# A change to a kernel

A Trainium2 kernel in raw Bass. Each change is traced through the code before it is run; then its result is given, and at the end why.

## The inputs

From the reference program:

~~~python
D_MODEL = 1024
BATCH = 1
SEQ = 256
DEPTH = 2
A_WIDTH = D_MODEL // 2
A_GROUPS = 4
A_GROUP_CH = A_WIDTH // A_GROUPS
A_CHUNK = 128
B_HEAD_DIM = 64
B_HEADS = (D_MODEL // 2) // B_HEAD_DIM
B_WIDTH = B_HEADS * B_HEAD_DIM
MOBA_BLOCK = 256
MOBA_TOPK = 3
MOBA_Q_CHUNK = 8
C_HEAD_DIM = 64
C_HEADS = D_MODEL // C_HEAD_DIM
C_WIDTH = C_HEADS * C_HEAD_DIM
DILATED_CONFIGS = ((128, 1), (512, 4), (2048, 16))
DIL_BLOCK = 128
EVEN_IN = 3 * A_WIDTH + 4 * B_WIDTH
EVEN_MIX = A_WIDTH + B_WIDTH
ODD_IN = 4 * C_WIDTH
N_EVEN = (DEPTH + 1) // 2
N_ODD = DEPTH // 2
NORM_EPS = 1e-6
kernel_name = "hybrid_gmlp_moba_dilated_trunk"
_drawn_inputs = setup_inputs
def setup_inputs(seed: int = 0) -> dict:
    key = jax.random.key(seed)
    ks = jax.random.split(key, 11)
    f32 = jnp.float32
    nrm = jax.random.normal
    return {
        "x": nrm(ks[0], (BATCH, SEQ, D_MODEL), f32),
        "norm_g": 1.0 + 0.05 * nrm(ks[1], (DEPTH, D_MODEL), f32),
        "final_norm_g": 1.0 + 0.05 * nrm(ks[2], (D_MODEL,), f32),
        "ab_w_in": nrm(ks[3], (N_EVEN, D_MODEL, EVEN_IN), f32) * D_MODEL ** -0.5,
        "ab_w_out": nrm(ks[4], (N_EVEN, EVEN_MIX, D_MODEL), f32) * EVEN_MIX ** -0.5,
        "gmlp_ln_g": 1.0 + 0.05 * nrm(ks[5], (N_EVEN, A_WIDTH), f32),
        "gmlp_ln_b": 0.02 * nrm(ks[6], (N_EVEN, A_WIDTH), f32),
        "gmlp_w_s": nrm(ks[7], (N_EVEN, A_GROUPS, A_CHUNK, A_CHUNK), f32) * A_CHUNK ** -0.5,
        "gmlp_b_s": 1.0 + 0.1 * nrm(ks[8], (N_EVEN, A_GROUPS, A_CHUNK), f32),
        "c_w_in": nrm(ks[9], (N_ODD, D_MODEL, ODD_IN), f32) * D_MODEL ** -0.5,
        "c_w_out": nrm(ks[10], (N_ODD, C_WIDTH, D_MODEL), f32) * C_WIDTH ** -0.5,
    }
def setup_inputs(seed=0):
    import zlib
    import numpy as np
    out = dict(_drawn_inputs(seed))
    spreads = {}
    factors = {'gmlp_ln_g': 6.24, 'gmlp_ln_b': 23.588, 'gmlp_b_s': 3.219}
    for name, (base, spread) in spreads.items():
        noise = np.random.default_rng([zlib.crc32(name.encode()), seed]).standard_normal(out[name].shape)
        drawn = base * np.exp(spread * noise) if base else spread * noise
        out[name] = __import__('jax').numpy.asarray(drawn.astype(out[name].dtype))
    for name, factor in factors.items():
        out[name] = (out[name] * factor).astype(out[name].dtype)
    return out
~~~

## The kernel

This version passes the check below. Parts that the changes do not touch are left out, as marked.

~~~python
import math
from contextlib import ExitStack
import concourse.bass as bass
from concourse import mybir
from concourse.alu_op_type import AluOpType as ALU
P = 128
SEQ = 256
TILES = SEQ // P
D = 1024
CHUNKS = D // P
BLOCK = 512
HALF_CHUNKS = CHUNKS // 2
HEAD = 64
EVEN_HEADS = 8
ODD_HEADS = 16
HEADS_OF_SET = 8
GROUPS = 4
EPS = 1e-6
SCALE = HEAD ** -0.5
MASKED = -1e30
GELU_C = math.sqrt(2.0 / math.pi)
GELU_A = 0.044715
RAW_SLOTS = 3
SPLIT_SLOTS = 9
SOON, AHEAD, RATE, MOST_TURNS, LAG = 4, 13, 2.0, 5.0, 2
HEADS_AT = (
    ((10, 14, 19, 23),
     (7, 9, 10, 12, 14, 17, 19, 21),
     (3, 3, 6, 9, 10, 12, 13, 17)),
    ((9, 13, 15, 20),
     (5, 7, 9, 10, 13, 14, 15, 18),
     (3, 4, 6, 7, 10, 10, 13, 14)),
    ((8, 11, 14, 21),
     (4, 5, 8, 9, 11, 12, 14, 17),
     (3, 3, 4, 4, 9, 9, 13, 14)),
)
EVEN_AT = (
    (8, ("gelu_inner", 3)), (9, ("gelu_outer", 3)), (10, ("layer_norm", 0)), (13, ("layer_norm", 1)),
    (20, ("mix", 0)), (26, ("mix", 1)), (24, ("gating", 0)), (29, ("y_pair", 0)), (29, ("y_pair", 1)),
    (25, ("gelu_inner", 5)), (27, ("gelu_outer", 5)), (27, ("mix_u", 0)), (30, ("mix_u", 1)),
    (37, ("gating", 1)), (43, ("y_pair", 2)), (44, ("y_pair", 3)),
)
NORM_AT = (
    (-13, ("residual", 0, 0)), (-10, ("residual", 0, 1)), (-6, ("scale", 0)), (-3, ("hidden", 0)),
    (-2, ("residual", 1, 0)), (4, ("residual", 1, 1)), (5, ("scale", 1)), (12, ("hidden", 1)),
)
ODD_AT = (
    (1, ("gating", 2)), (4, ("y_pair", 4)), (7, ("y_pair", 5)), (19, ("gating", 3)), (21, ("y_pair", 6)),
    (22, ("y_pair", 7)),
)
END_AT = (
    (12, ("residual", 2, 0)), (11, ("residual", 2, 1)), (7, ("scale", 2)), (9, ("residual", 3, 0)),
)
ROWS_AT, WINDOWS_AT = (3, -1)
WARM = 9
def plan():
    halves, groups, items = [], [], []
    def whole(matrix, column, kind, place):
        g = len(groups)
        groups.append((kind, place))
        for part in range(2):
            h = len(halves)
            halves.append((matrix, part * HALF_CHUNKS, column))
            items.extend((g, h, q, None) for q in range(2))
    def output(matrix, parts):
        g = len(groups)
        groups.extend([("residual", 0), ("residual", 1)])
        for part in parts:
            h = len(halves)
            halves.extend((matrix, part * HALF_CHUNKS, c * BLOCK) for c in range(2))
            for tile in range(TILES):
                items.extend((g + tile, h + c, q, c) for c in range(2) for q in range(2))
    u, v, ga, q, k, vv, gb = (i * BLOCK for i in range(7))
    whole("even_in", vv, "value", 0)
    whole("even_in", q, "query", 0)
    whole("even_in", k, "key", 0)
    whole("even_in", v, "gelu", 1)
    whole("even_in", gb, "gate", 1)
    whole("even_in", u, "gelu", 0)
    whole("even_in", ga, "gate", 0)
    output("even_out", (1, 0))
    g, h = len(groups), len(halves)
    groups.extend([("value_tile", 0), ("value_tile", 1)])
    halves.extend(("odd_in", part * HALF_CHUNKS, 2 * D + c * BLOCK) for c in range(2) for part in range(2))
    for tile in range(TILES):
        items.extend((g + tile, h + i, q, i // 2) for i in range(4) for q in range(2))
    for c in range(2):
        whole("odd_in", c * BLOCK, "query", c)
        whole("odd_in", D + c * BLOCK, "key", c)
    for c in range(2):
        whole("odd_in", 3 * D + c * BLOCK, "gate", c)
    output("odd_out", (0, 1))
    return halves, groups, items
HALVES, GROUPS_OF_BANKS, ITEMS = plan()
FIRST_ODD = GROUPS_OF_BANKS.index(("value_tile", 0))
LAST_ITEM_OF_GROUP = {item[0]: n for n, item in enumerate(ITEMS)}
LAST_ITEM_OF_QUARTER = {2 * item[1] + item[2]: n for n, item in enumerate(ITEMS)}
VALUE_KINDS = ("value", "value_tile")
SPLIT_KINDS = ("query", "key")
def steps():
    out = []
    for quarter in range(4):
        chunks = (2 * quarter, 2 * quarter + 1)
        if quarter < 2:
            for chunk in chunks:
                out += [("turned_x", chunk), ("first_round", chunk), ("first_rest", chunk)]
        else:
            out += [("turned_x", chunk) for chunk in chunks] + [("round", quarter), ("rest", quarter)]
    split = 4
# ... lines 110 to 113 left out
    def at(position, *what):
        extra.setdefault(position, []).extend(what)
    def heads(heads_set, start):
        for stage, places in zip(("values", "transpose", "scores"), HEADS_AT[heads_set]):
            for n, place in enumerate(places):
                at(start + place, (stage, heads_set * len(places) + n))
# ... lines 120 to 139 left out
    for n, item in enumerate(ITEMS):
        if n >= 2:
            turns = min(turns + (RATE if item[3] is None else RATE / 2), MOST_TURNS)
        for half in range(2):
            while half == 0 and n >= 2 and split < 2 * len(HALVES):
# ... lines 145 to 171 left out
def count_of_kind(kinds, group):
    return sum(k in kinds for k, _ in GROUPS_OF_BANKS[: group + 1])
def build(nc, x, x_turned, final_norm_g, ab_w_in, ab_w_out, gmlp_ln_g, gmlp_ln_b, gmlp_w_s, gmlp_b_s,
# ... lines 175 to 178 left out
    ACT = mybir.ActivationFunctionType
# ... lines 180 to 183 left out
    N_HEADS = EVEN_HEADS + ODD_HEADS
    ctx = ExitStack()
    with ctx:
        def sb(name, shape, dtype=fp32):
            return ctx.enter_context(nc.sbuf_tensor(name, shape, dtype))
        def sem(name):
            return ctx.enter_context(nc.semaphore(name))
# ... lines 191 to 197 left out
        ones = sb("ones", [P, P])
        hnT_hi = sb("hnT_hi", [P, CHUNKS, SEQ], fp32r)
        hnT_lo = sb("hnT_lo", [P, CHUNKS, SEQ], fp32r)
        yT_hi = sb("yT_hi", [P, CHUNKS, SEQ], fp32r)
        yT_lo = sb("yT_lo", [P, CHUNKS, SEQ], fp32r)
        q_own = sb("q_own", [P, HEADS_OF_SET, SEQ], fp32r)
        k_own = sb("k_own", [P, HEADS_OF_SET, SEQ], fp32r)
        k_low = sb("k_low", [P, HEADS_OF_SET, SEQ], fp32r)
        v = sb("v", [P, TILES, D])
        gate = sb("gate", [P, 2, TILES, BLOCK])
        y = sb("y", [P, TILES, D])
        tanh = sb("tanh", [P, TILES, BLOCK])
        probs = sb("probs", [P, 2, 3 * P])
        probsT = sb("probsT", [P, 2, 3 * P])
        least = sb("least", [P, N_HEADS, 2])
        den = sb("den", [P, N_HEADS, 2])
        rden = sb("rden", [P, N_HEADS, 2])
        mask_even = sb("mask_even", [P, 2 * P])
        mask_odd = sb("mask_odd", [P, 2 * P])
        ident = sb("ident", [P, P])
        bias_s = sb("bias_s", [P, GROUPS])
        sumsq = sb("sumsq", [P, 6, 2])
        rstd = sb("rstd", [P, 8])
        mean_square = sb("mean_square", [P, TILES])
        half_rstd = sb("half_rstd", [P, TILES])
        gelu_rstd = sb("gelu_rstd", [P, TILES])
        quarter_rstd2 = sb("quarter_rstd2", [P, TILES])
        ln_eps = sb("ln_eps", [P, TILES])
        power = sb("power", [P, 1])
        gain_of = sb("gain_of", [P, 2 * CHUNKS])
        moments = sb("moments", [P, TILES, nc.vector.BN_STATS_DIM])
        meanvar = sb("meanvar", [P, TILES, nc.vector.BN_AGGR_DIM])
        gain = gate[:, 0, :, :].rearrange("p a b -> p (a b)")
        xT = y[:].rearrange("p t c -> p (t c)").rearrange("p (k s) -> p k s", s=SEQ)
        first_x = hn[:, 1, 0:2 * CHUNKS + SEQ]
        first_gain, xT_0 = hn[:, 1, 0:2 * CHUNKS], hn[:, 1, 2 * CHUNKS:2 * CHUNKS + SEQ]
        rest_of_x = x_turned[:, 2 * CHUNKS:].rearrange("p (k s) -> p k s", s=SEQ)
        wsT = hn[:, 0, 0:BLOCK].rearrange("p (b t) -> p b t", t=P)
        q_stack = (yT_hi, yT_hi, q_own)
        k_twice = (yT_lo, yT_lo, k_own)
        ln_g, ln_b = v[:, 0, BLOCK:D], v[:, 1, BLOCK:D]
        rel4 = gate[:, 0, 0, 0:2 * P].bitcast(int32)
        rel16 = gate[:, 0, 0, 2 * P:4 * P].bitcast(int32)
        rel_i = gate[:, 1, 0, 0:2 * P].bitcast(int32)
        n_held = gate[:, 1, 1, 0:2 * P]
        part_a = gate[:, 0, 1, 0:2 * P]
        part_b = gate[:, 0, 1, 2 * P:4 * P]
        in_window = gate[:, 1, 1, 2 * P:4 * P]
        banks = [ctx.enter_context(nc.psum_tensor(f"products{i}", [P, BLOCK], fp32)) for i in range(4)]
        score_banks = [ctx.enter_context(nc.psum_tensor(f"scores{i}", [P, BLOCK], fp32)) for i in range(2)]
        turn_bank = ctx.enter_context(nc.psum_tensor("turned", [P, BLOCK], fp32))
        value_bank = ctx.enter_context(nc.psum_tensor("attended", [P, BLOCK], fp32))
        w_loaded = [sem(f"w_loaded{i}") for i in range(RAW_SLOTS)]
        x_loaded = [sem(f"x_loaded{i}") for i in range(TILES)]
        gains_kept = sem("gains_kept")
        xT_loaded = [sem(f"xT_loaded{i}") for i in range(5)]
        xT_hi, xT_lo = sem("xT_hi"), sem("xT_lo")
        first_hi, first_lo = sem("first_hi"), sem("first_lo")
        first_squares = sem("first_squares")
        rstd_parts = sem("rstd_parts")
        ones_ready = sem("ones_ready")
        rows_turned, rows_ready = sem("rows_turned"), sem("rows_ready")
        heads_scaled = sem("heads_scaled")
        final_gain_loaded = sem("final_gain_loaded")
        ws_loaded, ln_loaded, bias_loaded = sem("ws_loaded"), sem("ln_loaded"), sem("bias_loaded")
        stored = sem("stored")
        hi_ready, lo_ready = sem("hi_ready"), sem("lo_ready")
        products_done = sem("products_done")
        act_emptied, dve_emptied = sem("act_emptied"), sem("dve_emptied")
        heads_high, heads_low = sem("heads_high"), sem("heads_low")
        low_cleared = sem("low_cleared")
        keys_twice = [sem(f"keys_twice{i}") for i in range(2)]
        const_pool = sem("const_pool")
        iota_ready, mask_count = sem("iota_ready"), sem("mask_count")
        mask_built = sem("mask_built")
        ws_masked = sem("ws_masked")
        squares, with_eps, rstd_ready = sem("squares"), sem("with_eps"), sem("rstd_ready")
        with_gain, final_act = sem("with_gain"), sem("final_act")
        w_first = [sem(f"w_first{i}") for i in range(4)]
        added, scaled = sem("added"), sem("scaled")
        hidden_turned, hidden_hi, hidden_ready = sem("hidden_turned"), sem("hidden_hi"), sem("hidden_ready")
        scores_done, masked, probs_ready = sem("scores_done"), sem("masked"), sem("probs_ready")
        probs_turned, probsT_ready = sem("probs_turned"), sem("probsT_ready")
        values_done, inverted, attended = sem("values_done"), sem("inverted"), sem("attended")
        squared, inner_ready = sem("squared"), sem("inner_ready")
        tanh_ready = sem("tanh_ready")
        stats, stats2, centred, v_normed = sem("stats"), sem("stats2"), sem("centred"), sem("v_normed")
        ln_plus = sem("ln_plus")
        mix_done, mixed = sem("mix_done"), sem("mixed")
        gated = sem("gated")
        y_turned, y_hi, y_lo = sem("y_turned"), sem("y_hi"), sem("y_lo")
        def pair(group):
            return banks[2 * (group % 2)], banks[2 * (group % 2) + 1]
        def wait_emptied(engine, group):
            if GROUPS_OF_BANKS[group][0] in VALUE_KINDS:
                engine.wait_ge(act_emptied, count_of_kind(VALUE_KINDS, group))
            elif GROUPS_OF_BANKS[group][0] in SPLIT_KINDS:
                engine.wait_ge(heads_low, 2 * count_of_kind(SPLIT_KINDS, group))
            elif GROUPS_OF_BANKS[group][0] == "residual":
                engine.wait_ge(added, 2 * count_of_kind(("residual",), group))
            else:
                engine.wait_ge(dve_emptied, count_of_kind(("gate", "gelu"), group))
        def dve_emptied_before(group):
            return count_of_kind(("gate", "gelu"), group - 1)
        def tanh_writes_before(group):
            return TILES * dve_emptied_before(group)
        def value_column(head):
            return HEAD * (head if head < EVEN_HEADS else head - EVEN_HEADS)
        def rows_of(side):
            return slice(side * HEAD, (side + 1) * HEAD)
        def split_source(group):
            return (tanh[:, 0, :], tanh[:, 1, :]) if set_of_heads(group) == 0 else pair(group)
        def set_of_heads(group):
            return count_of_kind(SPLIT_KINDS, group - 1) // 2
        def heads_of(bank, side):
            return slice(4 * bank + side, 4 * bank + side + 3, 2)
        def y_place(n):
            first = (4, 6, 0, 2)[n] if n < HALF_CHUNKS else 2 * (n - HALF_CHUNKS)
            return first, (turn_bank if n in (1, 3, 7) else value_bank)
        block = ctx.enter_context(nc.Block())
        @block.sync
        def _(sp):
            for n, (matrix, chunk, column) in enumerate(HALVES):
# ... lines 321 to 324 left out
                if n == 0:
# ... lines 326 to 328 left out
                    sp.dma_start(w_raw[:, 0, 3], rows[:, 3]).then_inc(w_loaded[0], 16)
                    continue
                if n == 1:
                    sp.dma_start(w_raw[:, 1, 0:2], rows[:, 0:2]).then_inc(w_first[2], 16)
                    sp.dma_start(xT[:, 6:8], rest_of_x[:, 6:8]).then_inc(xT_loaded[4], 16)
                    sp.dma_start(w_raw[:, 1, 2:4], rows[:, 2:4]).then_inc(w_loaded[1], 16)
                    continue
                sp.dma_start(w_raw[:, n % RAW_SLOTS], rows).then_inc(w_loaded[n % RAW_SLOTS], 16)
                if n == 2:
# ... lines 338 to 351 left out
        def _(pool):
# ... lines 353 to 367 left out
            def root_of_squares(n):
                first, second = sumsq[:, n, 0:1], sumsq[:, n, 1:2]
                nth = n - TILES
                pool.wait_ge(squares, 2 * nth + 1)
                nc.gpsimd.tensor_scalar(first, first, EPS, None, ALU.add).then_inc(with_eps, 1)
                pool.wait_ge(squares, 2 * nth + 2)
                pool.wait_ge(with_eps, 2 * nth + 1)
                nc.gpsimd.tensor_tensor(first, first, second, ALU.add).then_inc(with_eps, 1)
                pool.wait_ge(with_eps, 2 * nth + 2)
                nc.gpsimd.tensor_tensor(rstd[:, n:n + 1], first, power[:], ALU.pow).then_inc(rstd_ready, 1)
            def first_root():
                pool.wait_ge(first_squares, TILES)
                nc.gpsimd.tensor_scalar(mean_square[:], mean_square[:], EPS, None, ALU.add).then_inc(rstd_parts, 1)
                pool.wait_ge(rstd_parts, 1)
                nc.gpsimd.tensor_tensor(rstd[:, 0:TILES], mean_square[:], power[:].to_broadcast([P, TILES]),
                                        ALU.pow).then_inc(rstd_parts, 1)
                pool.wait_ge(rstd_parts, 2)
                nc.gpsimd.tensor_scalar(half_rstd[:], rstd[:, 0:TILES], 0.5, None, ALU.mult).then_inc(rstd_parts, 1)
                nc.gpsimd.tensor_scalar(gelu_rstd[:], rstd[:, 0:TILES], math.sqrt(GELU_C * GELU_A), None, ALU.mult)
                nc.gpsimd.tensor_scalar(ln_eps[:], mean_square[:], 4 * EPS, None, ALU.mult)
                pool.wait_ge(rstd_parts, 3)
                nc.gpsimd.tensor_tensor(quarter_rstd2[:], half_rstd[:], half_rstd[:], ALU.mult).then_inc(rstd_parts, 1)
            pool.wait_ge(xT_loaded[0], 16)
            nc.gpsimd.tensor_copy(gain_of[:], first_gain).then_inc(gains_kept, 1)
            def second_copy(heads_set, i):
                to = k_twice[heads_set]
                pool.wait_ge(heads_high, 4 * heads_set + 2 + i + 1)
                for side in range(2):
                    nc.gpsimd.tensor_copy(to[rows_of(1 - side), heads_of(i, side), :],
                                          to[rows_of(side), heads_of(i, side), :].bitcast(fp32)
                                          ).then_inc(keys_twice[i], 1)
                    pool.wait_ge(keys_twice[i], 2 * heads_set + side + 1)
            first_root()
            nc.gpsimd.memset(k_low[:].bitcast(fp32), 0.0).then_inc(low_cleared, 1)
            pool.wait_ge(ws_loaded, 16)
            nc.gpsimd.affine_select(out=wsT, in_=wsT, compare_op=ALU.is_ge, fill=0.0, base=0,
                                    pattern=[[0, GROUPS], [1, P]], channel_multiplier=-1).then_inc(ws_masked, 1)
            pool.wait_ge(mask_built, 1)
            nc.gpsimd.affine_select(out=mask_odd[:], in_=mask_odd[:], compare_op=ALU.is_ge, fill=MASKED,
                                    base=P, pattern=[[-1, 2 * P]], channel_multiplier=1).then_inc(mask_built, 1)
            for i in range(2):
                pool.wait_ge(mask_built, 2)
                second_copy(0, i)
            for t in range(TILES):
                pool.wait_ge(stats2, t + 1)
                nc.gpsimd.tensor_tensor(meanvar[:, t, 1:2], meanvar[:, t, 1:2], ln_eps[:, t:t + 1],
                                        ALU.add).then_inc(ln_plus, 1)
                pool.wait_ge(ln_plus, 2 * t + 1)
                nc.gpsimd.tensor_tensor(rstd[:, 6 + t:7 + t], meanvar[:, t, 1:2], power[:],
                                        ALU.pow).then_inc(ln_plus, 1)
            root_of_squares(2)
            root_of_squares(3)
            for group in (1, 2):
                for i in range(2):
                    second_copy(group, i)
            pool.wait_ge(gated, 3)
            pool.dma_start(gain, final_norm_g[None, :].partition_broadcast(P)).then_inc(final_gain_loaded, 16)
            root_of_squares(4)
            root_of_squares(5)
        @block.scalar
        def _(act):
            nc.scalar.dma_start(first_x, x_turned[:, 0:2 * CHUNKS + SEQ]).then_inc(xT_loaded[0], 16)
            nc.scalar.dma_start(xT[:, 1:2], rest_of_x[:, 1:2]).then_inc(xT_loaded[1], 16)
            nc.scalar.dma_start(xT[:, 2:4], rest_of_x[:, 2:4]).then_inc(xT_loaded[2], 16)
            nc.scalar.dma_start(xT[:, 4:6], rest_of_x[:, 4:6]).then_inc(xT_loaded[3], 16)
            act.wait_ge(const_pool, 1)
            nc.scalar.activation(rstd[:, 0:1], power[:], ACT.Tanh)
            def square_sum(n, c):
                t = n % TILES
                nc.scalar.activation(tanh[:, t, :], h[:, t, c * BLOCK:(c + 1) * BLOCK], ACT.Square,
                                     scale=D ** -0.5, accum_out=sumsq[:, n, c:c + 1]).then_inc(squares, 1)
            def hidden_high(t):
                act.wait_ge(gains_kept, 1)
                for i, bank in enumerate((score_banks, (turn_bank, value_bank))[t]):
                    act.wait_ge(hidden_turned, 2 * t + i + 1)
                    for c in range(4):
                        gain_col = CHUNKS + 4 * i + c
                        last = nc.scalar.mul(hnT_hi[:, 4 * i + c, t * P:(t + 1) * P], bank[:, c * P:(c + 1) * P],
                                             gain_of[:, gain_col:gain_col + 1])
                    last.then_inc(hidden_hi, 1)
            for step in order:
                what, n = step[0], step[1]
                if what == "turned_x":
                    act.wait_ge(xT_loaded[0], 16)
                    act.wait_ge(xT_loaded[(0, 1, 2, 2, 3, 3, 4, 4)[n]], 16)
                    nc.scalar.mul(hnT_hi[:, n, :], xT[:, n, :] if n else xT_0,
                                  first_gain[:, n:n + 1]).then_inc(xT_hi, 1)
                elif what == "squares":
                    whole = tanh[:].rearrange("p t c -> p (t c)")
                    for t in range(TILES):
                        act.wait_ge(x_loaded[t], 16)
                        if t:
                            act.wait_ge(first_squares, t)
                        nc.scalar.activation(whole, h[:, t, :], ACT.Square, scale=D ** -0.5,
                                             accum_out=mean_square[:, t:t + 1]).then_inc(first_squares, 1)
                elif what == "first_round":
                    act.wait_ge((w_first[0], w_first[1], w_first[3], w_loaded[0])[n], 16)
                    nc.scalar.copy(w_hi[:, n // 2, n % 2, :], w_raw[:, 0, n, :]).then_inc((first_hi, hi_ready)[n % 2], 1)
                elif what == "rows_copy":
                    act.wait_ge(rows_turned, 1)
                    nc.scalar.copy(rstd_rows[:], turn_bank[:, 0:SEQ]).then_inc(rows_ready, 1)
                elif what == "round":
                    half, quarter = n // 2, n % 2
                    if n == 2:
                        act.wait_ge(w_first[2], 16)
                    else:
                        act.wait_ge(w_loaded[half % RAW_SLOTS], 16 * (half // RAW_SLOTS + 1))
                    if n >= SPLIT_SLOTS:
                        act.wait_ge(products_done, LAST_ITEM_OF_QUARTER[n - SPLIT_SLOTS] + 1)
                    part = slice(2 * quarter, 2 * quarter + 2)
                    nc.scalar.copy(w_hi[:, n % SPLIT_SLOTS, :, :],
                                   w_raw[:, half % RAW_SLOTS, part, :]).then_inc(hi_ready, 1)
                elif what == "evacuate":
                    kind, place = GROUPS_OF_BANKS[n]
                    act.wait_ge(products_done, LAST_ITEM_OF_GROUP[n] + 1)
                    if kind in SPLIT_KINDS:
                        to = (q_stack if kind == "query" else k_twice)[set_of_heads(n)]
                        for i, bank in enumerate(split_source(n)):
                            if set_of_heads(n) == 0:
                                act.wait_ge(heads_scaled, 2 * count_of_kind(SPLIT_KINDS, n - 1) + i + 1)
                            for side in range(2):
                                rows = rows_of(side)
                                last = nc.scalar.copy(to[rows, heads_of(i, side), :],
                                                      bank[rows, :].rearrange("p (a b) -> p a b", b=SEQ))
                            last.then_inc(heads_high, 1)
                    elif kind == "value":
                        act.wait_ge(rstd_parts, 2)
                        for t, bank in enumerate(pair(n)):
                            last = nc.scalar.mul(v[:, t, 0:BLOCK], bank[:], rstd[:, t:t + 1])
                        last.then_inc(act_emptied, 1)
                    elif kind == "value_tile":
                        for c, bank in enumerate(pair(n)):
                            last = nc.scalar.mul(v[:, place, c * BLOCK:(c + 1) * BLOCK], bank[:], 0.5)
                        last.then_inc(act_emptied, 1)
                    elif kind == "gate":
                        if dve_emptied_before(n):
                            act.wait_ge(dve_emptied, dve_emptied_before(n))
                        for t, bank in enumerate(pair(n)):
                            half = half_rstd[:, t:t + 1] if n < FIRST_ODD else 0.5
                            if t == 0 and n < FIRST_ODD:
                                act.wait_ge(rstd_parts, 4)
                            nc.scalar.activation(tanh[:, t, :], bank[:], ACT.Tanh, scale=half).then_inc(tanh_ready, 1)
                elif what == "gelu_inner":
                    act.wait_ge(products_done, LAST_ITEM_OF_GROUP[n] + 1)
                    if dve_emptied_before(n):
                        act.wait_ge(dve_emptied, dve_emptied_before(n))
                    act.wait_ge(rstd_parts, 4)
                    for t, bank in enumerate(pair(n)):
                        nc.scalar.activation(y[:, t, 0:BLOCK], bank[:], ACT.Square,
                                             scale=gelu_rstd[:, t:t + 1]).then_inc(squared, 1)
                elif what == "gelu_outer":
                    first = TILES * sum(k == "gelu" for k, _ in GROUPS_OF_BANKS[:n])
                    for t in range(TILES):
                        act.wait_ge(inner_ready, first + t + 1)
                        nc.scalar.activation(tanh[:, t, :], y[:, t, 0:BLOCK], ACT.Tanh,
                                             scale=rstd[:, t:t + 1]).then_inc(tanh_ready, 1)
                elif what == "scores":
                    act.wait_ge(masked, n + 1)
                    for t, (a, b) in enumerate(((0, P), (P, 3 * P))):
                        last = nc.scalar.activation(probs[:, n % 2, a:b], probs[:, n % 2, a:b], ACT.Exp,
# ... lines 528 to 530 left out
                elif what == "transpose":
                    act.wait_ge(probs_turned, n + 1)
                    if n >= 2:
                        act.wait_ge(values_done, n // 2)
                    nc.scalar.copy(probsT[:, n % 2, :], turn_bank[:, 0:3 * P]).then_inc(probsT_ready, 1)
                elif what == "y_pair":
                    act.wait_ge(y_turned, n + 1)
                    chunk, bank = y_place(n)
                    nc.scalar.copy(yT_hi[:, chunk:chunk + 2, :],
                                   bank[:].rearrange("p (a b) -> p a b", b=SEQ)).then_inc(y_hi, 1)
                elif what == "residual":
                    act.wait_ge(added, 2 * n + step[2] + 1)
                    if n or step[2]:
                        act.wait_ge(squares, 2 * n + step[2])
                    square_sum(n + 2, step[2])
                elif what == "hidden":
                    hidden_high(n)
                elif what == "scale" and n >= 2:
                    act.wait_ge(rstd_ready, n + 1)
                    act.wait_ge(with_gain, n - 1)
                    cols = hn[:, n % TILES, BLOCK:D]
                    nc.scalar.mul(cols, cols, rstd[:, n + 2:n + 3]).then_inc(final_act, 1)
        @block.vector
        def _(dve):
            def chain(instruction, semaphore, value):
                instruction.then_inc(semaphore, 1)
                dve.wait_ge(semaphore, value)
            def windows():
                dve.wait_ge(iota_ready, 2)
                nc.vector.tensor_scalar(rel4, rel_i, 3, None, ALU.bitwise_and)
                chain(nc.vector.tensor_scalar(rel16, rel_i, 15, None, ALU.bitwise_and), mask_count, 1)
                nc.vector.tensor_scalar(part_a, rel4, 0.0, None, ALU.is_equal)
                chain(nc.vector.tensor_scalar(part_b, rel16, 0.0, None, ALU.is_equal), mask_count, 2)
                chain(nc.vector.tensor_tensor(n_held, part_a, part_b, ALU.add), mask_count, 3)
                chain(nc.vector.tensor_tensor(n_held, n_held, in_window, ALU.add), mask_count, 4)
                nc.vector.tensor_scalar(part_a, n_held, 2.0, math.log(2.0) / SCALE, ALU.is_equal, ALU.mult)
                nc.vector.tensor_scalar(part_b, n_held, 3.0, math.log(3.0) / SCALE, ALU.is_equal, ALU.mult)
                chain(nc.vector.tensor_scalar(mask_odd[:], n_held, 0.5, MASKED, ALU.is_lt, ALU.mult), mask_count, 5)
                chain(nc.vector.tensor_tensor(mask_odd[:], mask_odd[:], part_a, ALU.add), mask_count, 6)
                nc.vector.tensor_tensor(mask_odd[:], mask_odd[:], part_b, ALU.add).then_inc(mask_built, 1)
            def scale_tile(n, times):
                t = n % TILES
                source = h
                if n >= 2 * TILES:
                    source = hn
                    dve.wait_ge(final_gain_loaded, 16)
                    for c in range(2):
                        cols = slice(c * BLOCK, (c + 1) * BLOCK)
                        last = nc.vector.tensor_tensor(hn[:, t, cols], h[:, t, cols], gain[:, cols], ALU.mult)
                    last.then_inc(with_gain, 1)
                    dve.wait_ge(with_gain, t + 1)
                dve.wait_ge(rstd_ready, n - 1)
                for c in range(times):
                    cols = slice(c * BLOCK, (c + 1) * BLOCK)
                    nc.vector.tensor_scalar(hn[:, t, cols], source[:, t, cols], rstd[:, n:n + 1], None,
                                            ALU.mult).then_inc(scaled, 1)
            def hidden_low(t):
                dve.wait_ge(gains_kept, 1)
                for i, bank in enumerate((score_banks, (turn_bank, value_bank))[t]):
                    dve.wait_ge(hidden_hi, 2 * t + i + 1)
                    for c in range(4):
                        gain_col = CHUNKS + 4 * i + c
                        place = (slice(None), 4 * i + c, slice(t * P, (t + 1) * P))
                        last = nc.vector.scalar_tensor_tensor(
                            out=hnT_lo[place], in0=bank[:, c * P:(c + 1) * P], scalar=gain_of[:, gain_col:gain_col + 1],
                            in1=hnT_hi[place].bitcast(fp32), op0=ALU.mult, op1=ALU.subtract)
                    last.then_inc(hidden_ready, 1)
            for step in order:
                what, n = step[0], step[1]
                if what == "rest":
                    half, quarter = n // 2, n % 2
                    dve.wait_ge(hi_ready, n + 1)
                    part = slice(2 * quarter, 2 * quarter + 2)
                    nc.vector.tensor_tensor(w_lo[:, n % SPLIT_SLOTS, :, :], w_raw[:, half % RAW_SLOTS, part, :],
                                            w_hi[:, n % SPLIT_SLOTS, :, :].bitcast(fp32),
                                            ALU.subtract).then_inc(lo_ready, 1)
                elif what == "first_rest":
                    dve.wait_ge((first_hi, hi_ready)[n % 2], n // 2 + 1)
                    nc.vector.tensor_tensor(w_lo[:, n // 2, n % 2, :], w_raw[:, 0, n, :],
                                            w_hi[:, n // 2, n % 2, :].bitcast(fp32),
                                            ALU.subtract).then_inc((first_lo, lo_ready)[n % 2], 1)
                elif what == "turned_x":
                    dve.wait_ge(xT_hi, n + 1)
                    nc.vector.scalar_tensor_tensor(
                        out=hnT_lo[:, n, :], in0=xT[:, n, :] if n else xT_0, scalar=first_gain[:, n:n + 1],
                        in1=hnT_hi[:, n, :].bitcast(fp32), op0=ALU.mult, op1=ALU.subtract).then_inc(xT_lo, 1)
                elif what == "evacuate" and GROUPS_OF_BANKS[n][0] in SPLIT_KINDS:
                    heads_set = set_of_heads(n)
                    banks_before = 2 * count_of_kind(SPLIT_KINDS, n - 1)
                    if heads_set == 0:
                        dve.wait_ge(products_done, LAST_ITEM_OF_GROUP[n] + 1)
                        dve.wait_ge(rows_ready, 1)
                        if banks_before:
                            dve.wait_ge(heads_high, banks_before)
                            dve.wait_ge(heads_low, banks_before)
                        for i, bank in enumerate(pair(n)):
                            nc.vector.tensor_tensor(
                                tanh[:, i, :].rearrange("p (a b) -> p a b", b=SEQ),
                                bank[:].rearrange("p (a b) -> p a b", b=SEQ),
                                rstd_rows[:].unsqueeze(1).to_broadcast([P, 2, SEQ]), ALU.mult).then_inc(heads_scaled, 1)
                    if GROUPS_OF_BANKS[n][0] == "key":
                        dve.wait_ge(low_cleared, 1)
                        if heads_set:
                            dve.wait_ge(scores_done, HEADS_OF_SET * heads_set)
                    for i, bank in enumerate(split_source(n)):
                        dve.wait_ge(heads_high, banks_before + i + 1)
                        for side in range(2):
                            rows, those = rows_of(side), heads_of(i, side)
                            if GROUPS_OF_BANKS[n][0] == "query":
                                high = q_stack[heads_set][rows, those, :]
                                to = q_stack[heads_set][rows_of(1 - side), those, :]
                            else:
                                high = k_twice[heads_set][rows, those, :]
                                to = k_low[rows, those, :]
                            last = nc.vector.tensor_tensor(to, bank[rows, :].rearrange("p (a b) -> p a b", b=SEQ),
                                                           high.bitcast(fp32), ALU.subtract)
                        last.then_inc(heads_low, 1)
                elif what == "evacuate" and GROUPS_OF_BANKS[n][0] == "gate":
                    for t, bank in enumerate(pair(n)):
                        dve.wait_ge(tanh_ready, tanh_writes_before(n) + t + 1)
                        last = nc.vector.scalar_tensor_tensor(
                            out=gate[:, GROUPS_OF_BANKS[n][1], t, :], in0=tanh[:, t, :], scalar=1.0, in1=bank[:],
                            op0=ALU.add, op1=ALU.mult)
                    last.then_inc(dve_emptied, 1)
                elif what == "gelu_inner":
                    first = TILES * sum(k == "gelu" for k, _ in GROUPS_OF_BANKS[:n])
                    for t, bank in enumerate(pair(n)):
                        dve.wait_ge(squared, first + t + 1)
                        nc.vector.scalar_tensor_tensor(out=y[:, t, 0:BLOCK], in0=y[:, t, 0:BLOCK], scalar=GELU_C,
                                                       in1=bank[:], op0=ALU.add, op1=ALU.mult
                                                       ).then_inc(inner_ready, 1)
                elif what == "gelu_outer":
                    place = GROUPS_OF_BANKS[n][1] * BLOCK
                    if place == 0:
                        dve.wait_ge(mix_done, TILES)
                    for t, bank in enumerate(pair(n)):
                        dve.wait_ge(tanh_ready, tanh_writes_before(n) + t + 1)
                        last = nc.vector.scalar_tensor_tensor(
                            out=hn[:, t, place:place + BLOCK], in0=tanh[:, t, :], scalar=1.0, in1=bank[:],
                            op0=ALU.add, op1=ALU.mult)
                    last.then_inc(dve_emptied, 1)
                elif what == "layer_norm":
# ... lines 673 to 678 left out
                    nc.vector.scalar_tensor_tensor(out=vt, in0=vt, scalar=meanvar[:, n, 0:1], in1=ln_g,
                                                   op0=ALU.subtract, op1=ALU.mult).then_inc(centred, 1)
                    dve.wait_ge(centred, n + 1)
                    dve.wait_ge(ln_plus, 2 * n + 2)
                    nc.vector.scalar_tensor_tensor(out=vt, in0=vt, scalar=rstd[:, 6 + n:7 + n], in1=ln_b,
                                                   op0=ALU.mult, op1=ALU.add).then_inc(v_normed, 1)
                elif what == "mix_u":
                    dve.wait_ge(mix_done, n + 1)
                    dve.wait_ge(bias_loaded, 16)
                    dve.wait_ge(dve_emptied, dve_emptied_before(5) + 1)
                    for g in range(GROUPS):
                        cols = slice(g * P, (g + 1) * P)
                        last = nc.vector.scalar_tensor_tensor(
                            out=y[:, n, cols], in0=score_banks[n][:, cols], scalar=bias_s[:, g:g + 1],
                            in1=hn[:, n, cols], op0=ALU.add, op1=ALU.mult)
                    last.then_inc(mixed, 1)
                elif what == "gating":
                    for t in range(TILES):
                        if n == 1:
                            dve.wait_ge(mixed, TILES)
                            dve.wait_ge(dve_emptied, dve_emptied_before(6) + 1)
                            last = nc.vector.scalar_tensor_tensor(
                                out=y[:, t, 0:BLOCK], in0=y[:, t, 0:BLOCK], scalar=quarter_rstd2[:, t:t + 1],
                                in1=gate[:, 0, t, :], op0=ALU.mult, op1=ALU.mult)
                        else:
                            c = {0: 1, 2: 0, 3: 1}[n]
# ... lines 705 to 707 left out
                            if n == 0:
                                last = nc.vector.scalar_tensor_tensor(
                                    out=y[:, t, cols], in0=y[:, t, cols], scalar=half_rstd[:, t:t + 1],
                                    in1=gate[:, c, t, :], op0=ALU.mult, op1=ALU.mult)
                            else:
                                last = nc.vector.tensor_tensor(y[:, t, cols], y[:, t, cols], gate[:, c, t, :], ALU.mult)
                    last.then_inc(gated, 1)
                elif what == "scores":
# ... lines 716 to 728 left out
                elif what == "values":
# ... lines 730 to 733 left out
                    nc.vector.tensor_tensor(
                        y[:, :, column:column + 2 * HEAD].rearrange("p t (a d) -> p a t d", a=2),
                        value_bank[:, 0:4 * HEAD].rearrange("p (a t d) -> p a t d", a=2, t=TILES),
                        rden[:, pair_of, :].unsqueeze(3).to_broadcast([P, 2, TILES, HEAD]),
                        ALU.mult).then_inc(attended, 1)
                elif what == "y_pair":
                    chunk, bank = y_place(n)
# ... lines 741 to 758 left out
        def _(pe):
            def turn(to, of):
                return nc.tensor.matmul(to, of, ident[:], is_transpose=True, start=True, stop=True)
            def hidden_turn(t):
                for i, bank in enumerate((score_banks, (turn_bank, value_bank))[t]):
                    pe.wait_ge(scaled, 2 * t + i + 1)
                    for c in range(4):
                        last = turn(bank[:, c * P:(c + 1) * P], hn[:, t, (4 * i + c) * P:(4 * i + c + 1) * P])
                    last.then_inc(hidden_turned, 1)
            pe.wait_ge(ones_ready, 1)
            for _ in range(WARM):
                nc.tensor.matmul(value_bank[:, 0:P], ones[:], ones[:], start=True, stop=True)
            started = set()
            pairs_valued = pairs_turned = 0
            for step in order:
                what, n = step[0], step[1]
                if what == "product":
# ... lines 776 to 779 left out
                    if half_item == 0:
# ... lines 781 to 789 left out
                        if kind == "value_tile":
                            pe.wait_ge(hidden_ready, 2 * place + (chunk0 > 0) + 1)
                    hi, lo = (yT_hi, yT_lo) if kind == "residual" else (hnT_hi, hnT_lo)
                    r = 2 * quarter + half_item
                    chunk = chunk0 + r
# ... lines 795 to 808 left out
                    else:
                        if side is None:
                            targets = [(t, pair(group)[t]) for t in range(TILES)]
                        else:
                            targets = [(place, pair(group)[side])]
                        if kind == "value":
# ... lines 815 to 817 left out
                            else:
                                pe.wait_ge(hi_ready, n + 1)
                            pe.wait_ge(xT_lo, chunk + 1)
                            for x_part in (hi, lo):
                                for t, to in targets:
# ... lines 823 to 829 left out
                            else:
                                continue
                            for c in (half_item,) if by_chunk else (0, 1):
                                for t, to in targets:
                                    last = nc.tensor.matmul(to[:], hi[:, chunk0 + 2 * quarter + c, t * P:(t + 1) * P],
                                                            w_lo[:, slot, c, :], start=False, stop=ends and c == 1)
                            if half_item == 1:
                                last.then_inc(products_done, 1)
                            continue
                        for t, to in targets:
                            rows = slice(t * P, (t + 1) * P)
# ... lines 841 to 922 left out
_NAMES = ("x", "x_turned", "final_norm_g", "ab_w_in", "ab_w_out", "gmlp_ln_g", "gmlp_ln_b", "gmlp_w_s",
          "gmlp_b_s", "c_w_in", "c_w_out")
def kernel(**inputs):
# ... lines 926 to 935 left out
    for name in _NAMES:
        a = np.ascontiguousarray(laid[name])
        arrays[f"in_{name}"] = a
        args.append(nc.dram_tensor(f"in_{name}", a.shape, mybir.dt.from_np(a.dtype), kind="ExternalInput").ap())
    out = nc.dram_tensor("out_0", (1, SEQ, D), mybir.dt.float32, kind="ExternalOutput").ap()
# ... lines 941 to 944 left out
~~~

## The check

Each version is built for the chip and then run in the instruction-level simulator with its race detector on. The run must end, and the outputs must be finite and agree with the reference within bounds. A version can fail by a data race, a semaphore race, a deadlock, NaN or inf, wrong values, a read of memory that it has not written, or a refusal by the build. The simulator fills memory that was never written with NaN and refuses most reads of bytes that still belong to an earlier tile.

## Change 1, to the kernel above

~~~diff
--- before.py
+++ after.py
@@ -52,7 +52,7 @@
     (12, ("residual", 2, 0)), (11, ("residual", 2, 1)), (7, ("scale", 2)), (9, ("residual", 3, 0)),
 )
 ROWS_AT, WINDOWS_AT = (3, -1)
-WARM = 9
+WARM = 8
 def plan():
     halves, groups, items = [], [], []
     def whole(matrix, column, kind, place):
@@ -251,7 +251,7 @@
         x_loaded = [sem(f"x_loaded{i}") for i in range(TILES)]
         gains_kept = sem("gains_kept")
         xT_loaded = [sem(f"xT_loaded{i}") for i in range(5)]
-        xT_hi, xT_lo = sem("xT_hi"), sem("xT_lo")
+        xT_first, xT_hi, xT_lo = sem("xT_first"), sem("xT_hi"), sem("xT_lo")
         first_hi, first_lo = sem("first_hi"), sem("first_lo")
         first_squares = sem("first_squares")
         rstd_parts = sem("rstd_parts")
@@ -448,10 +448,11 @@
             for step in order:
                 what, n = step[0], step[1]
                 if what == "turned_x":
+                    if n < 2:
+                        continue
                     act.wait_ge(xT_loaded[0], 16)
-                    act.wait_ge(xT_loaded[(0, 1, 2, 2, 3, 3, 4, 4)[n]], 16)
-                    nc.scalar.mul(hnT_hi[:, n, :], xT[:, n, :] if n else xT_0,
-                                  first_gain[:, n:n + 1]).then_inc(xT_hi, 1)
+                    act.wait_ge(xT_loaded[(2, 2, 3, 3, 4, 4)[n - 2]], 16)
+                    nc.scalar.mul(hnT_hi[:, n, :], xT[:, n, :], first_gain[:, n:n + 1]).then_inc(xT_hi, 1)
                 elif what == "squares":
                     whole = tanh[:].rearrange("p t c -> p (t c)")
                     for t in range(TILES):
@@ -610,7 +611,14 @@
                                             w_hi[:, n // 2, n % 2, :].bitcast(fp32),
                                             ALU.subtract).then_inc((first_lo, lo_ready)[n % 2], 1)
                 elif what == "turned_x":
-                    dve.wait_ge(xT_hi, n + 1)
+                    if n < 2:
+                        dve.wait_ge(xT_loaded[0], 16)
+                        dve.wait_ge(xT_loaded[n], 16)
+                        nc.vector.tensor_scalar(hnT_hi[:, n, :], xT[:, n, :] if n else xT_0, first_gain[:, n:n + 1],
+                                                None, ALU.mult).then_inc(xT_first, 1)
+                        dve.wait_ge(xT_first, n + 1)
+                    else:
+                        dve.wait_ge(xT_hi, n - 1)
                     nc.vector.scalar_tensor_tensor(
                         out=hnT_lo[:, n, :], in0=xT[:, n, :] if n else xT_0, scalar=first_gain[:, n:n + 1],
                         in1=hnT_hi[:, n, :].bitcast(fp32), op0=ALU.mult, op1=ALU.subtract).then_inc(xT_lo, 1)
~~~

### Trace

1. The diff, hunk by hunk.
 - `WARM = 9` becomes 8: one fewer warm-up matmul into `value_bank[:, 0:P]`.
 - A semaphore `xT_first` is added beside `xT_hi`, `xT_lo`.
 - ScalarE `turned_x`: n = 0, 1 are skipped. For n = 2..7 the wait tuple is re-indexed by n - 2, and `xT_hi` now gets 6 increments instead of 8.
 - VectorE `turned_x`: n = 0, 1 now write `hnT_hi[:, n, :]` on VectorE, increment `xT_first`, and wait for it. For n ≥ 2 the wait is `xT_hi >= n - 1`. The subtraction into `hnT_lo` and its `xT_lo` increment stay.

2. WARM. The loop issues `nc.tensor.matmul(value_bank[:, 0:P], ones[:], ones[:], start=True, stop=True)` with no semaphore. No count depends on the number of trips in the printed lines. Each has start set, so no partial sum carries over. Closed.

3. ScalarE waits for n ≥ 2. The old tuple (0,1,2,2,3,3,4,4) at n = 2..7 gives 2,2,3,3,4,4. The new tuple at n - 2 = 0..5 gives 2,2,3,3,4,4, the same. Loads agree: `xT[:, 2:4]` on `xT_loaded[2]`, `xT[:, 4:6]` on [3], `xT[:, 6:8]` on [4] from the sync queue. The dropped `if n else xT_0` branch mattered at n = 0 only.

4. `xT_hi` counts. ScalarE takes n = 2..7 in order, as printed in `steps()`: quarters 0 and 1 give chunks 0..3, quarters 2 and 3 give 4..7. After chunk n the value is n - 1: n = 2 gives 1, n = 7 gives 6. VectorE waits n - 1, thus 1 at n = 2, 4 at n = 5 and 6 at n = 7. All are reachable and exact.

5. Who else waits on `xT_hi`? Its declaration, the ScalarE increment and the VectorE wait are printed. The tensor queue shows `pe.wait_ge(xT_lo, chunk + 1)` before `for x_part in (hi, lo)`. Lines 815 to 817 and 823 to 829 are left out; 815 to 817 hold the branch paired with `pe.wait_ge(hi_ready, n + 1)`, which by its place concerns `first_hi`/`hi_ready`. A wait on `xT_hi` for chunk + 1 there would stall at chunk 6 (7 > 6), but the visible `xT_lo` wait covers both x parts, so a second wait has no purpose. The diff touches nothing there; the unseen lines are not guessed at.

6. Does `xT_lo` cover the high half now? For n = 0, VectorE writes `hnT_hi[:, 0, :]`, increments `xT_first` to 1 on completion, waits `xT_first >= 1`, then issues the subtraction, which increments `xT_lo` to 1. TensorE seeing `xT_lo >= 1` comes after both writes. For n = 1: `xT_first` 2, wait 2, `xT_lo` 2. For n = 2: ScalarE's `xT_hi` 1, VectorE waits 1, `xT_lo` 3. The matmul of `hi` at chunk c therefore follows its writer, whichever engine wrote it.

7. Same-engine read after write on VectorE. The VectorE page of the Trainium skill warns that the pipeline flush does not make a dependent read safe without a semaphore. Here `dve.wait_ge(xT_first, n + 1)` stands between the write of `hnT_hi[:, n, :]` and its read as `in1`. One engine increments, in order, so values 1 and 2 each have one meaning.

8. Input readiness on VectorE. For n = 0: `xT_0` and `first_gain` lie in `first_x = hn[:, 1, 0:2 * CHUNKS + SEQ]`, loaded whole with `xT_loaded[0]` += 16; both waits are on index 0. For n = 1: `xT[:, 1:2]` goes to `xT_loaded[1]`; VectorE waits for [0] and [1] at 16. Before the change VectorE read these through ScalarE's `xT_hi`; it now waits on DMA semaphores itself. Each semaphore gets one 16, the full completion count.
 For n ≥ 2 the subtraction reads `xT[:, n, :]` on VectorE: ScalarE waited for the load before incrementing `xT_hi`, so the order is transitive. `first_gain` on VectorE was waited for directly at n = 0.

9. Does removal of ScalarE's early waits strip order from later ScalarE work? It keeps `xT_loaded[0]` at n = 2. It no longer waits on `xT_loaded[1]`. The bytes of `xT[:, 1]` are `y[:, 0, 256:512]`. ScalarE later writes `y[:, t, 0:BLOCK]` in `gelu_inner` of group 3. That follows `products_done`, which follows TensorE's `xT_lo >= 8` for group 0, which follows VectorE's reads of chunk 1 and its load wait. Ordered transitively.
 Likewise `hn[:, 1, 0:272]`: its next writer (VectorE in `gelu_outer`) comes after those reads. ScalarE reads `first_gain` up to n = 7, before `xT_hi` = 6, which VectorE awaited.

10. `hnT_hi[:, 0:2]` reuse: ScalarE's `hidden_high` overwrites it, after `hidden_turned`. Previously ScalarE itself wrote chunks 0 and 1; is the write-after-write with VectorE ordered? `hidden_turned` follows TensorE's transposes on an in-order queue that earlier waited `xT_lo`; the chain through `scaled` passes VectorE too. TensorE's old reads precede via `products_done` and the residual chain. Ordered.

11. Deadlock by queue order. VectorE at `turned_x` 0 waits only for DMAs on the ScalarE queue, issued at its head before `const_pool`, and for its own increment of `xT_first`. `("turned_x", 0), ("first_round", 0), ("first_rest", 0), ("turned_x", 1)...`: ScalarE runs `first_round` 0 and 1 unhindered, giving `first_hi` 1 and `hi_ready` 1; VectorE's `first_rest` 0 and 1 wait for 1 each. ScalarE does not wait on VectorE there. At quarter 1, ScalarE `turned_x` 2 needs `xT_loaded[2]` only. No cycle. Lines 120 to 139, unseen, may place other steps, but the step order is shared and unaltered.

12. Operands and arithmetic. `hnT_hi` is fp32r; other VectorE instructions already write fp32r with fp32 inputs (`w_lo`, `hnT_lo`). `tensor_scalar(out, in, pointer, None, ALU.mult)` has the form used in `scale_tile`. Inputs and output start at partition 0 in SBUF. Is the fp32r rounding the same as on ScalarE? Whatever value lands in `hnT_hi` is read back by the subtraction, so hi + lo still restores x times gain. If VectorE did not round on writing fp32r, lo would be 0 and precision could differ; the passing code writes fp32r from VectorE for the low halves, and matmul reads those. The Trainium skill does not say how the write rounds.

13. Semaphore room: one more against the 256 on the core, of which some are reserved. The printed declarations come to under 100 including lists.

14. Weighing. No fault follows from the printed lines. The riskiest new access is VectorE's read-back of `hnT_hi[:, n, :]`, closed by `dve.wait_ge(xT_first, n + 1)`; the residual risks are an unseen `xT_hi` consumer and fp32r rounding on VectorE. The forecast is a pass.

Verdict before the run: it passes the check (chance of passing: 88 in 100).

### Result

The version passed the check. It also gave the right result on a Trainium2 chip.

## Why change 1 passed

A near version failed with a semaphore race:

~~~text
SemaphoreRace: Activation (I-265) increments semaphore 111:xT_hi from 2 to 3 and is not ordered after DVE (I-801)'s wait for it >= 1, which can be met by DVE (I-799) (incremented it to 1) and also by this update: on hardware the wait may pass after either.
~~~

From that version to this one:

~~~diff
--- before.py
+++ after.py
@@ -252,5 +252,5 @@
         gains_kept = sem("gains_kept")
         xT_loaded = [sem(f"xT_loaded{i}") for i in range(5)]
-        xT_hi, xT_lo = sem("xT_hi"), sem("xT_lo")
+        xT_first, xT_hi, xT_lo = sem("xT_first"), sem("xT_hi"), sem("xT_lo")
         first_hi, first_lo = sem("first_hi"), sem("first_lo")
         first_squares = sem("first_squares")
@@ -616,6 +616,8 @@
                         dve.wait_ge(xT_loaded[n], 16)
                         nc.vector.tensor_scalar(hnT_hi[:, n, :], xT[:, n, :] if n else xT_0, first_gain[:, n:n + 1],
-                                                None, ALU.mult).then_inc(xT_hi, 1)
-                    dve.wait_ge(xT_hi, n + 1)
+                                                None, ALU.mult).then_inc(xT_first, 1)
+                        dve.wait_ge(xT_first, n + 1)
+                    else:
+                        dve.wait_ge(xT_hi, n - 1)
                     nc.vector.scalar_tensor_tensor(
                         out=hnT_lo[:, n, :], in0=xT[:, n, :] if n else xT_0, scalar=first_gain[:, n:n + 1],
~~~

The change splits the writers of `hnT_hi`: VectorE writes chunks 0 and 1, ScalarE chunks 2 to 7. The easiest thing to break was the count that VectorE waits on. In this version each of the two semaphores has one incrementing engine. VectorE raises `xT_first` to 1 and 2, and `dve.wait_ge(xT_first, n + 1)` orders its write before its own read as `in1`. ScalarE raises `xT_hi` to 1..6, and `dve.wait_ge(xT_hi, n - 1)` asks for 1 at n = 2 and 6 at n = 7.

The near version let both engines increment `xT_hi`: VectorE ended its write with `.then_inc(xT_hi, 1)` and waited `dve.wait_ge(xT_hi, n + 1)`. In `turned_x` ScalarE waits only for loads, so nothing there held its increments behind VectorE's. The message shows this: VectorE's wait for 1 can be met by its own I-799 or by ScalarE's I-265. If ScalarE's came first, the subtraction could read `hnT_hi[:, 0, :]` before it was written. The rule, from the message: a wait must not be satisfiable also by a second increment that is ordered neither after it nor after the increments that it counts. The separate `xT_first` removes the second source.

The trace in hindsight. The forecast was right. Steps 4, 6 and 7 decided it: six ScalarE increments against waits of 1 to 6, and for `xT_first` "One engine increments, in order, so values 1 and 2 each have one meaning", which is exactly what the near version lacked. Step 11 also holds: ScalarE's later chunks need only loads, which is why a shared semaphore would race. Recounted, one phrase of step 11 is false: ScalarE's `turned_x` 2 does not need `xT_loaded[2]` only, since it also waits for `xT_loaded[0]`, as step 9 says; that is a load too, so the conclusion stands. Step 5 rested on left-out tensor lines and step 11 partly on left-out step placements; the pass settles both doubts, since a wait for 7 on `xT_hi` would have hung. The rounding doubt in step 12 is settled to the extent that the outputs agreed in the check and on the chip.

To carry over. When part of a producer's work moves to another engine, check that no wait can also be met by another engine's increment that is ordered neither after the wait nor after the increments that it counts, and recount the waits on both the new and the old semaphore.
